# A change to a kernel

A Trainium2 kernel in raw Bass. Each change is traced through the code before it is run; then its result is given, and at the end why.

## The inputs

From the reference program:

~~~python
D_MODEL = 2048
BATCH = 1
SEQ = 256
DEPTH = 1
DEC_BATCH = 8
DEC_SEQ = 8
PAST_LEN = 2048
PAGE_SIZE = 128
N_META = 16
MIX_WIDTH = D_MODEL
GLA_WIDTH = MIX_WIDTH // 2
GLA_HEADS = 4
GLA_DV = GLA_WIDTH // GLA_HEADS
GLA_DK = GLA_DV // 2
GLA_KEY_WIDTH = GLA_HEADS * GLA_DK
GLA_RANK = 16
GLA_GATE_NORM = 16.0
GLA_CHUNK = 64
S5_WIDTH = MIX_WIDTH - GLA_WIDTH
S5_GROUP = 16
S5_GROUPS = S5_WIDTH // S5_GROUP
S5_STATE = 64
N_GROUPS = 4
EXPERTS_PER_GROUP = 8
N_EXPERTS = N_GROUPS * EXPERTS_PER_GROUP
EXPERT_HIDDEN = D_MODEL // 4
TOP_K = 2
EXPERT_BLOCK = 128
EPS = 1e-6
IN_COLS = 2 * GLA_KEY_WIDTH + 2 * GLA_WIDTH + GLA_RANK + S5_WIDTH
kernel_name = 'hymba_gla_s5_hmoe_step'
~~~

The reference program's inputs, by name, type and shape:

~~~text
x_prompt: float32 [1, 256, 2048]
x_sample: float32 [8, 8, 2048]
state_gla: float32 [1, 8, 4, 128, 256]
state_s5_re: float32 [1, 8, 64, 64]
state_s5_im: float32 [1, 8, 64, 64]
meta: float32 [16, 2048]
g_mix: float32 [1, 2048]
w_in: float32 [1, 2048, 4112]
w_gk2: float32 [1, 16, 512]
b_gk: float32 [1, 512]
g_gla: float32 [1, 4, 256]
lam_re: float32 [1, 64, 64]
lam_im: float32 [1, 64, 64]
log_dt: float32 [1, 64]
s5_b_re: float32 [1, 64, 64, 16]
s5_b_im: float32 [1, 64, 64, 16]
s5_c_re: float32 [1, 64, 16, 64]
s5_c_im: float32 [1, 64, 16, 64]
d_skip: float32 [1, 64, 16]
w_glu: float32 [1, 1024, 1024]
b_glu: float32 [1, 1024]
w_out: float32 [1, 2048, 2048]
g_ffn: float32 [1, 2048]
w_rg: float32 [1, 2048, 4]
b_rg: float32 [1, 4]
w_re: float32 [1, 4, 2048, 8]
b_re: float32 [1, 4, 8]
w_gate: float32 [1, 32, 2048, 512]
w_up: float32 [1, 32, 2048, 512]
w_down: float32 [1, 32, 512, 2048]
g_final: float32 [2048]
~~~

## The kernel

This version passes the check below. Parts that the changes do not touch are left out, as marked.

~~~python
import math
from contextlib import ExitStack
import concourse.bass as bass
from concourse import mybir
F32 = mybir.dt.float32
I32 = mybir.dt.int32
U32 = mybir.dt.uint32
BF16 = mybir.dt.bfloat16
ALU = mybir.AluOpType
ACT = mybir.ActivationFunctionType
AX = mybir.AxisListType
D = 2048
KT = D // 128
N_META, SEQ, NSEQ, DSEQ = 16, 256, 8, 8
NPRE = N_META + SEQ
NS = NSEQ * DSEQ
T = NPRE + NS
TO = SEQ + NS
XT_ROWS = T // 3
H, DK, DV = 4, 128, 256
RANK = 16
G, P, GC = 64, 64, 16
NJ = G * P // 128
CL = 32
NCP = (NPRE + CL - 1) // CL
PADT = NCP * CL - NPRE
NCS = NS // CL
NCH = NCP + NCS
# ... lines 29 to 32 left out
SLOTS = EPR * CAP
NA = 2 * TO
# ... lines 35 to 39 left out
OFF_Q, OFF_K, OFF_V, OFF_R, OFF_A, OFF_U = 0, 512, 1024, 2048, 3072, 3088
MAGIC = 1.5 * 2.0 ** 23
TWO_PI_1 = 6.28125
TWO_PI_2 = 0.0019350051879882812
TWO_PI_3 = 2.0 * math.pi - TWO_PI_1 - TWO_PI_2
BIG = 3.0e38
# ... lines 46 to 63 stand in the diff
    def __call__(self, ins):
        ins.then_inc(self.sem, 1)
        self.n += 1
    def sync(self):
        if self.n:
            self.eng.wait_ge(self.sem, self.n)
class Region:
    def __init__(self, arena, start, size):
        self.arena, self.at, self.end = arena, start, start + size
    def take(self, *shape, parts=128):
        n = int(math.prod(shape))
        a = self.arena[0:parts, self.at:self.at + n]
        self.at += n
        assert self.at <= self.end, (self.at, self.end)
        if len(shape) == 1:
            return a
        names = "abcd"[:len(shape)]
        return a.rearrange(f"p ({' '.join(names)}) -> p {' '.join(names)}", **dict(zip(names[1:], shape[1:])))
def bc(ap, axis, n):
    shape = list(ap.shape)
    assert shape[axis] == 1
    shape[axis] = n
    return ap.broadcast_to(shape)
def build(nc, A):
    ctx = ExitStack()
    with ctx:
        def sem(name):
            return ctx.enter_context(nc.semaphore(name))
        arena = ctx.enter_context(nc.sbuf_tensor("arena", [128, ARENA], F32))
        ps = ctx.enter_context(nc.psum_tensor("ps", [128, 8, 512], F32))
        SIZE_A, SIZE_B, SIZE_C, SIZE_D = 24576, 8192, 5120, 12288
        at_b = SIZE_A
        at_c = at_b + SIZE_B
# ... lines 97 to 99 left out
        E = ra.take(2, 2, 4 * T)
        E = [E[:, b].rearrange("p r (j t) -> p r j t", j=4) for b in range(2)]
# ... lines 102 to 113 left out
        wgk = ra.take(H * DK, parts=RANK)
        wa = ra.take(KT, RANK)
# ... lines 116 to 134 left out
        slot = r.take(SLOTS)
# ... lines 136 to 138 left out
        r = Region(arena, at_b + D, SIZE_B - D)
        xT = r.take(KT, SLOTS)
# ... lines 141 to 144 left out
        rt = Region(arena, at_b + SIZE_B - 1024, 1024)
        mixT = Region(arena, at_c, SIZE_C).take(16, TO)
        hnT = Region(arena, at_c, SIZE_C).take(KT, TO)
        r = Region(arena, at_c, SIZE_C)
        Os = r.take(D)
        slotB, ewtB = r.take(2, TO), r.take(2, TO)
        Wh, Wsel = r.take(2, TO), r.take(TO)
        diag = Region(arena, at_c, D).take(3, 4, 128)
        r = Region(arena, at_c, 8 * TO)
        lam_ld = r.take(2, 128, parts=NJ)
        st_ld = r.take(4, 128)
        b_ld = r.take(2, NJ * GC)
        prm = r.take(21, NJ)
# ... lines 158 to 163 stand in the diff
        at_z = r.at
        zT = r.take(8, TO)
        at_S = r.at
        S = r.take(H, DV)
        BT = r.take(2, 8, 128)
        CT = r.take(2, 8, 128)
        at_m = r.at
        hl = r.take(2, 9, NJ)
# ... lines 172 to 175 left out
        pad = Region(arena, at_z, 2560).take(2, 8, 128)
        c_ld = Region(arena, at_S, 1024).take(2, 8, P)
        r = Region(arena, at_d, 2816)
        P1, P2 = r.take(2, T), r.take(2, T)
        Gs = [r.take(2, T), r.take(2, T)]
        ets = Region(arena, at_d, 1344).take(4, 17, 16)
        hrow = Region(arena, at_d, 6144).take(3, D)
        hn = Region(arena, at_d + 6144, 6144).take(3, D)
        r = Region(arena, at_x, ARENA - at_x)
        ident = r.take(128)
        cmaskP = r.take(128)
        hmask = r.take(H)
# ... lines 188 to 194 stand in the diff
        dec = [r.take(T), r.take(T)]
        r = Region(arena, at_x2, 2688)
        Kexp = r.take(H * SPC, 128)
        Vn = [r.take(DV) for _ in range(2)]
        gffn = Region(arena, at_x2, 2688).take(D)
        gfin = Region(arena, at_x2, 2688).take(D)
        hlT = Region(arena, at_x2, 2688).take(6, 128)
        r = Region(arena, at_x2 + D, 640)
        Wr = r.take(KT, NG + NE)
        br = r.take(NG + NE)
        ssp = r.take(3, 8)
        wrg_ld = Region(arena, at_d + 6144, 64).take(KT, NG)
        wre_ld = Region(arena, at_d + 6208, 512).take(NG, KT, EPG)
# ... lines 208 to 231 left out
        logT = Region(arena, at_b + D, 2 * TO).take(2, TO, parts=NL)
        ovcmp = r.take(EPR * NOP, NE)
        ovf = r.take(EPR * NOP)
        hjunk = Region(arena, at_d + 6144 + 1024, 256).take(256)
        xss = Region(arena, at_g + 1024, 16).take(2, 3)
# ... lines 237 to 242 left out
        small_loaded = sem("small_loaded")
        s5_loaded = sem("s5_loaded")
        ldt_loaded = sem("ldt_loaded")
        c_loaded = sem("c_loaded")
        masks_made = sem("masks_made")
        ident_made = sem("ident_made")
# ... lines 249 to 254 stand in the diff
        prm_ready = sem("prm_ready")
        h0_ready = sem("h0_ready")
        dt_ready = sem("dt_ready")
# ... lines 258 to 268 left out
        scanned = sem("scanned")
        rotated = sem("rotated")
        h_used = sem("h_used")
        hl_saved = sem("hl_saved")
# ... lines 273 to 341 left out
        LATE = [HALF[j + 3] if j + 3 < NJ else HALF[-1] + 2 * (j + 4 - NJ) for j in range(NJ)]
        bu_at = {h: [j for j in range(NJ) if HALF[j] == h] for h in range(2 * len(TILES))}
        y_at = {h: [j for j in range(NJ) if LATE[j] == h] for h in range(2 * len(TILES))}
# ... lines 345 to 349 left out
        TR = [128, 128, 64]
        BU = [(2, 3), (5, 6)]
        (LR, LI, LDT, DT, X, TH, N_, R_, T1, T2, CARG, MAG, SI, CO, ABR, ABI, DEN, RDEN, FR, FI) = range(20)
        def pr(i):
            return prm[:, i, :]
        def st_count(c):
            return 2 * min(c, NCP) + 2 * SPC * max(c - NCP, 0)
# ... lines 357 to 365 stand in the diff
        def _(sp):
            w_in = A["w_in"][0].rearrange("(p k) n -> p k n", k=KT)
            w_glu = A["w_glu"][0].rearrange("(k p) n -> p k n", p=128)
            w_out = A["w_out"][0].rearrange("(k p) n -> p k n", p=128)
            xp, xs = A["x_prompt"][0], A["x_sample"].rearrange("b t d -> (b t) d")
            def load_chunk(n):
                kind, i = CHUNKS[n]
                if n >= 2:
                    k0, i0 = CHUNKS[n - 2]
                    if k0 == "out":
                        sp.wait_ge(wout_done, 3 * (i0 + 1))
                    else:
                        sp.wait_ge(proj_done, TIDX[(k0, 2 * i0 + 1)] + 1)
                if kind == "glu":
                    src, dst = w_glu[:, :, 256 * i:256 * i + 256], ring[n % 2][:, 0:2048]
                elif kind == "out":
                    src, dst = w_out[:, :, 256 * i:256 * i + 256], ring[n % 2]
                else:
# ... lines 384 to 389 stand in the diff
            sp.dma_start(xr[N_META:XT_ROWS, 0, :], xp[0:96, :]).then_inc(x_loaded[0], 16)
            sp.dma_start(xr[:, 1, :], xp[96:208, :]).then_inc(x_loaded[1], 16)
            sp.dma_start(xr[0:48, 2, :], xp[208:256, :]).then_inc(x_loaded[2], 16)
            sp.dma_start(xr[48:112, 2, :], xs).then_inc(x_loaded[2], 16)
            load_chunk(0)
            for r_, name in enumerate(("state_s5_re", "state_s5_im")):
                src = A[name][0].rearrange("b (j g) p -> (b j) (g p)", g=2)
                for m in range(2):
                    sp.dma_start(st_ld[:, 2 * r_ + m, :], src[128 * m:128 * m + 128, :]).then_inc(s5_loaded, 16)
            for r_, name in enumerate(("s5_b_re", "s5_b_im")):
                src = A[name][0].rearrange("(j g) p c -> (g p) j c", g=2)
                sp.dma_start(b_ld[:, r_, :].rearrange("p (j c) -> p j c", c=GC), src).then_inc(s5_loaded, 16)
            load_chunk(1)
# ... lines 403 to 411 stand in the diff
                          .then_inc(ss_loaded[0], 16)
                if n == CIDX[("glu", 2)]:
                    sp.wait_ge(proj_done, TIDX[("glu", 0)])
                    for s_ in range(SPC):
                        sp.dma_start(sstate[1][:, s_], A["state_gla"][0, SPC + s_].rearrange("h k v -> k h v"))\
                          .then_inc(ss_loaded[1], 16)
            def expert_weights(e, first, pieces):
                for j in pieces:
                    if j < 8:
                        src = A[("w_gate", "w_up")[j % 2]][0].rearrange("e (p k) n -> e p (k n)", k=KT)
                        src = src[bass.ds(e, 1), :, 2048 * (j // 2):2048 * (j // 2 + 1)]
                    else:
                        src = A["w_down"][0][bass.ds(e, 1), 128 * (j - 8):128 * (j - 7), :]
                    if first is not None:
                        sp.wait_ge(weights_used, 12 * first + j - 11)
                    sp.dma_start(wpiece[j], src.rearrange("e p n -> (e p) n")).then_inc(piece_loaded[j], 16)
            sp.wait_ge(st_added, 2 * st_count(NCH))
            sp.dma_start(A["new_gla_prompt"][0, 0].rearrange("h k v -> k h v"), S).then_inc(s_stored, 16)
            for i in range(2):
                sp.dma_start(A["new_gla_sample"][0, SPC * i:SPC * i + SPC].rearrange("s h k v -> k s h v"), sstate[i])\
                    .then_inc(states_stored, 16)
            for i in range(2, 8):
                load_chunk(CIDX[("out", i)])
                if i == 2:
                    sp.wait_ge(mix_gla, 2 * (NCH - 1))
                    sp.wait_ge(states_stored, 32)
# ... lines 438 to 441 left out
            sp.wait_ge(small_done, 1)
            n_over = sp.value_load(novf[0:1, 0:1], min_val=0, max_val=NOP)
            with sp.Fori(0, NOP) as o:
                with sp.If(n_over > o):
                    for i in range(EPR):
                        e = sp.value_load(ovexp[0:1, bass.ds(EPR * o + i, 1)], min_val=0, max_val=NE - 1)
                        expert_weights(e, EPR * o + (NE + i), range(12))
                sp.nop()
            outs = [A["y_prompt"][0, 0:128, :], A["y_prompt"][0, 128:256, :], A["y_sample"].rearrange("b t d -> (b t) d")]
            for t in range(3):
                sp.wait_ge(fin_ready, t + 1)
                sp.dma_start(outs[t], hn[0:TR[t], t, :]).then_inc(y_stored, 16)
            sp.wait_ge(y_stored, 48)
        @block.gpsimd
        def _(pool):
# ... lines 457 to 461 left out
                                        pattern=pattern, channel_multiplier=mult)
            st(gp.memset(ident, 1.0))
# ... lines 464 to 484 stand in the diff
                st(keep(m, [[-w, 128 // w], [0, w]], 0, 1))
            for m, w in ((hmask, CL), (hsmask, DSEQ)):
# ... lines 487 to 500 left out
            m8 = prm[:, 20, 0:8]
            par = prm[:, 20, 8:10]
# ... lines 503 to 516 left out
            def mul(o, a, b):
                st(gp.tensor_tensor(o, a, b, ALU.mult))
# ... lines 519 to 522 left out
            pool.wait_ge(prm_ready, 1)
# ... lines 524 to 617 left out
            for lvl, (tab, w) in enumerate([(Bt, 2), (Bt, 4), (Bt, 8), (At, 1), (At, 2), (At, 4), (At, 8), (At, 16)]):
                n = e2[lvl % 2]
                cmul(tuple(x.unsqueeze(2) for x in n), tuple(x.unsqueeze(2) for x in e), e, 1)
# ... lines 621 to 627 left out
            for r_ in range(2):
                pv = pad[:, r_].rearrange("p c (g x) -> p c g x", g=2)
                for g2 in range(2):
                    st(gp.tensor_scalar(pv[:, :, g2, :], c_ld[:, r_], par[:, g2:g2 + 1], 1.0 if r_ == 0 else -1.0,
                                        ALU.mult, ALU.mult))
            st.sync()
            pool.sem_inc(pad_ready, 1)
            pool.wait_ge(xn_turned, 12)
            for hf in range(2):
# ... lines 637 to 658 stand in the diff
            for r_, name in enumerate(("re", "im")):
                pool.dma_start(A[f"new_s5_{name}_prompt"].rearrange("l b (j g) p -> (l b j) (g p)", g=2),
                               hlT[0:NJ, 3 * r_, :]).then_inc(stores, 16)
                dst = A[f"new_s5_{name}_sample"].rearrange("l b (j g) p -> (l b j) (g p)", g=2)
                for m in range(2):
                    pool.dma_start(dst[128 * m:128 * m + 128, :], hlT[:, 3 * r_ + 1 + m, :]).then_inc(stores, 16)
            pool.wait_ge(st_added, 2 * st_count(NCH))
            pool.wait_ge(mix_s5, 8)
            pool.wait_ge(s_stored, 16)
            pool.dma_start(hrow[:, 0, :], A["x_prompt"][0, 0:128, :]).then_inc(res_loaded, 16)
            pool.dma_start(hrow[:, 1, :], A["x_prompt"][0, 128:256, :]).then_inc(res_loaded, 16)
            pool.dma_start(hrow[0:NS, 2, :], A["x_sample"].rearrange("b t d -> (b t) d")).then_inc(res_loaded, 16)
            pool.wait_ge(stores, 6 * 16)
            pool.dma_start(gffn, A["g_ffn"].broadcast_to([128, D])).then_inc(ffn_loaded, 16)
            pool.dma_start(wrg_ld, A["w_rg"][0].rearrange("(p k) g -> p k g", k=KT)).then_inc(ffn_loaded, 16)
            pool.dma_start(wre_ld, A["w_re"][0].rearrange("g (p k) e -> p g k e", k=KT)).then_inc(ffn_loaded, 16)
            pool.dma_start(br[:, 0:NG], A["b_rg"].broadcast_to([128, NG])).then_inc(ffn_loaded, 16)
            pool.dma_start(br[:, NG:], A["b_re"].rearrange("l g e -> l (g e)").broadcast_to([128, NE])).then_inc(ffn_loaded, 16)
            pool.wait_ge(ffn_loaded, 80)
            gp.tensor_copy(Wr[:, :, 0:NG], wrg_ld).then_inc(wr_ready, 1)
            for g_ in range(NG):
                gp.tensor_copy(Wr[:, :, NG + EPG * g_:NG + EPG * g_ + EPG], wre_ld[:, g_]).then_inc(wr_ready, 1)
# ... lines 681 to 706 left out
            pool.dma_start(gfin, A["g_final"].rearrange("(a d) -> a d", a=1).broadcast_to([128, D])).then_inc(gfin_loaded, 16)
# ... lines 708 to 711 left out
            for m in range(1, NROUND):
                pool.wait_ge(row_known, m)
                pool.wait_ge(x_turned, 4 * m)
                pool.indirect_dma_start(out=xrow, out_offset=None, in_=hn_rows,
                                        in_offset=bass.IndirectOffsetOnAxis(ap=rowid, axis=0),
                                        bounds_check=TO - 1, oob_is_err=False).then_inc(rows_loaded, 16)
        @block.scalar
        def _(act):
# ... lines 720 to 725 stand in the diff
                st(sc.activation(warm, ident[0:1, 0:1], func))
            load_table(ACT.Sqrt)
            def square(t):
# ... lines 729 to 737 left out
            root(1)
            square(2)
            root(2)
# ... lines 741 to 749 stand in the diff
            sc.activation(h0.rearrange("p r b j -> p (r b j)"), ps[:, 7, :], ACT.Copy).then_inc(h0_ready, 1)
            act.wait_ge(arg_ready, 2)
            sc.activation(pr(MAG), pr(X), ACT.Exp).then_inc(trig_ready, 1)
            sc.activation(pr(SI), pr(R_), ACT.Sin).then_inc(trig_ready, 1)
            sc.activation(pr(CO), pr(CARG), ACT.Sin).then_inc(trig_ready, 1)
            def turn_copies(k):
                dst = (BT, CT)[k]
                for i in range(4):
                    act.wait_ge(pad_turned, 4 * k + i + 1)
                    out = dst[:, i // 2, 4 * (i % 2):4 * (i % 2) + 4, :].rearrange("p c x -> p (c x)")
                    sc.activation(out, ps[:, TB[k][i], :], ACT.Copy).then_inc((bt_ready, ct_ready)[k], 1)
            def decay(j):
# ... lines 762 to 764 left out
                if j >= 2:
                    act.wait_ge(scanned, 2 * (j - 1))
                sc.activation(dec[j % 2], s5mask, ACT.Copy, scale=prm[:, MAG, j:j + 1]).then_inc(dec_ready, 1)
            def keep_last(j):
                act.wait_ge(rotated, 2 * (j + 1))
                sc.activation(hl[:, :, :, j], h_last(Q1[j % 2]), ACT.Copy).then_inc(hl_saved, 1)
            def evacuate(p):
                kind, i = TILES[p]
                act.wait_ge(proj_done, p + 1)
                src = ps[:, p % 2, 0:T]
                if kind == "u":
                    sc.activation(uT[:, i, :], src, ACT.Copy).then_inc(proj_read, 1)
                elif kind == "a":
                    act.wait_ge(xn_turned, 12)
                    sc.activation(aT, ps[0:RANK, p % 2, 0:T], ACT.Copy).then_inc(proj_read, 1)
                elif kind in "qkv":
                    if kind == "v" and i == 0:
                        act.wait_ge(xn_turned, 12)
                    if kind == "v":
                        h_, dst = i // 2, vT[:, i % 2].rearrange("p c (h i) -> p c h i", i=CL)
                    else:
                        h_, dst = i, qT if kind == "q" else kT
                    scale = DK ** -0.5 if kind == "q" else 1.0
                    st(sc.activation(dst[:, 0, h_, PADT:CL], src[:, 0:N_META], ACT.Copy, scale=scale))
                    sc.activation(dst[:, 1:, h_, :], src[:, N_META:].rearrange("p (c i) -> p c i", i=CL), ACT.Copy,
# ... lines 790 to 795 stand in the diff
                elif kind == "r":
                    sc.activation(rT[:, i, :], src[:, 0:TO], ACT.Silu).then_inc(proj_read, 1)
                else:
                    if i >= 2:
                        act.wait_ge(mix_s5, i - 1)
                    sc.activation(glu_t[i % 2], src[:, 0:TO], ACT.Sigmoid, bias=bglu[:, i:i + 1]).then_inc(proj_read, 1)
            def gates():
                act.wait_ge(rotated, 2 * NJ)
                act.wait_ge(proj_read, TIDX[("gk", 3)] + 1)
# ... lines 805 to 816 left out
            def copy_v(c):
                act.wait_ge(front_done, c + 1)
                if c >= 2:
                    act.wait_ge(st_done, st_count(c - 1))
                sc.activation(Vn[c % 2], ps[:, 4, 0:DV], ACT.Copy).then_inc(v_copied, 1)
            def read_o(c):
                if c >= 1:
                    act.wait_ge(o_done, c)
                    st(sc.activation(junk, ps[:, 6, 0:DV], ACT.Square, accum_out=gss[:, c - 1:c]))
                    sc.activation(o_all[:, c - 1, :], ps[:, 6, 0:DV], ACT.Copy).then_inc(o_read, 1)
# ... lines 827 to 833 stand in the diff
                if p == PAD_C_TILE:
                    turn_copies(1)
                for h_ in (2 * p, 2 * p + 1):
                    for j in bu_at[h_]:
                        decay(j)
                    for j in y_at[h_]:
                        keep_last(j)
                if p == TIDX[("r", 6)]:
# ... lines 842 to 850 stand in the diff
                evacuate(p)
                if TILES[p] == ("glu", 6):
                    act.wait_ge(o_rstd, 1)
                    scale_o(range(5))
                if TILES[p] == ("glu", 7):
# ... lines 856 to 863 stand in the diff
                              ACT.Copy).then_inc(hl_copied, 1)
            load_table(ACT.Sqrt)
            for i in range(8):
# ... lines 867 to 874 left out
            for n in range(12):
                t, g_ = n // 4, n % 4
                act.wait_ge(hn_turned, n + 1)
                sc.activation(hnT[:, 4 * g_:4 * g_ + 4, 128 * t:128 * t + TR[t]],
                              ps[:, XB[n % 4], 0:4 * TR[t]].rearrange("p (k t) -> p k t", k=4), ACT.Copy).then_inc(hnT_ready, 1)
            load_table(ACT.Exp)
            act.wait_ge(logits_done, 1)
            sc.activation(logT[:, 1], ps[64:64 + NL, 7, 0:TO], ACT.Copy).then_inc(logitsT_ready, 1)
# ... lines 883 to 886 left out
            def expert(m, i, inputs):
# ... lines 888 to 897 left out
                for x in range(2):
                    sc.activation(Os[CAP * i:CAP * i + CAP, 512 * x:512 * x + 512],
                                  ps[CAP * x:CAP * x + CAP, 6 + i % 2, :], ACT.Copy).then_inc(out_a, 1)
# ... lines 901 to 931 left out
        @block.vector
        def _(dve):
# ... lines 934 to 939 left out
                dve.wait_ge(xn_sqrt, t + 1)
                ve.reciprocal(xss[0:XT_ROWS, 1, t:t + 1], v).then_inc(xn_rstd, 1)
# ... lines 942 to 947 stand in the diff
            root_inverse(2)
            scale(2)
            dve.wait_ge(gmix_loaded, 16)
            for n in range(12):
                t, g = n // 4, n % 4
                dve.wait_ge(xn_turned, n + 1)
                ve.tensor_tensor(xnT[:, 4 * g:4 * g + 4, XT_ROWS * t:XT_ROWS * t + XT_ROWS],
                                 ps[:, XB[n % 4], 0:4 * XT_ROWS].rearrange("p (k t) -> p k t", k=4),
                                 bc(gmix[:, 4 * g:4 * g + 4].unsqueeze(2), 2, XT_ROWS), ALU.mult).then_inc(xn_ready, 1)
            dve.wait_ge(arg_ready, 1)
            ve.reciprocal(pr(RDEN), pr(DEN)).then_inc(dt_ready, 1)
            def tables(c):
                e = E[c % 2]
                if c >= 2:
                    dve.wait_ge(rotated, 8 * (c - 1))
                a = [bc(At[:, r_, 4 * c:4 * c + 4, :].unsqueeze(3), 3, 16) for r_ in range(2)]
                b = [bc(Bt[:, r_, 4 * c:4 * c + 4, :].unsqueeze(2), 2, 17) for r_ in range(2)]
                if c:
                    dve.wait_ge(scanned, 8 * c - 4)
# ... lines 967 to 974 left out
                for r_ in range(2):
                    st(ve.tensor_copy(e[:, r_, :, NPRE:T].rearrange("p j (s t) -> p j s t", t=DSEQ),
                                      bc(e[:, r_, :, 0:DSEQ].unsqueeze(2), 2, NSEQ)))
                st.sync()
            def forward(j):
                c, q = j // 4, j % 4
                cs, sn = (bc(E[c % 2][:, r_:r_ + 1, q, :], 1, 2) for r_ in range(2))
                bu = ps[:, BU[j % 2][0]:BU[j % 2][1] + 1, 0:T]
                if j:
                    dve.wait_ge(scanned, 2 * j)
                st.sync()
                dve.wait_ge(bu_done, 2 * (j + 1))
                st(ve.tensor_tensor(P1, cs, bu, ALU.mult))
                ve.tensor_tensor(P2, sn, bu, ALU.mult).then_inc(bu_read, 1)
                st.sync()
                dve.wait_ge(bu_read, j + 1)
                st(ve.tensor_tensor(P1[:, 0], P1[:, 0], P2[:, 1], ALU.add))
                st(ve.tensor_tensor(P1[:, 1], P1[:, 1], P2[:, 0], ALU.subtract))
                st.sync()
                first = P1[:, :, NPRE:T:DSEQ]
                st(ve.tensor_tensor(first, first, ah0[:, :, j, :], ALU.add))
                dve.wait_ge(dec_ready, j + 1)
                if j >= 2:
                    dve.wait_ge(rotated, 2 * (j - 1))
                st.sync()
# ... lines 1000 to 1007 stand in the diff
            tables(0)
            for j in range(NJ):
# ... lines 1010 to 1015 stand in the diff
            def flat(x):
                return x.rearrange("p c h i -> p (c h i)")
            dve.wait_ge(proj_read, TIDX[("gk", 3)] + 1)
# ... lines 1019 to 1021 left out
            st(ve.scalar_tensor_tensor(out=flat(bG), in0=flat(bG), scalar=0.0, in1=flat(en), op0=ALU.min, op1=ALU.subtract))
# ... lines 1023 to 1037 left out
            dve.wait_ge(rotated, 2 * NJ)
# ... lines 1039 to 1044 left out
            ve.tensor_tensor(bp, bc(lastp, 2, CL), bp, ALU.subtract).then_inc(gate_b, 1)
            ve.tensor_tensor(bs, bc(lasts, 2, DSEQ), bs, ALU.subtract).then_inc(gate_b, 1)
# ... lines 1047 to 1051 left out
            def front(c):
# ... lines 1053 to 1056 left out
                if c == 0:
                    dve.wait_ge(hl_saved, NJ)
# ... lines 1059 to 1070 left out
            def add_states(c):
                n = 2 * SPC if c >= NCP else 2
                for i in range(n):
                    dve.wait_ge(st_done, st_count(c) + i + 1)
                    for x in range(2):
                        src = ps[:, 2 + i % 2, 256 * x:256 * x + 256]
                        if c < NCP:
                            h_ = 2 * i + x
                            dst, dcol = S[:, h_], eb[:, c, h_, CL - 1:CL]
                        else:
                            s_, h_ = i // 2, 2 * (i % 2) + x
                            dst = sstate[c - NCP][:, s_, h_]
                            dcol = eb[:, c, h_, DSEQ * s_ + DSEQ - 1:DSEQ * s_ + DSEQ]
# ... lines 1084 to 1087 left out
                        ve.scalar_tensor_tensor(out=dst, in0=dst, scalar=dcol, in1=src, op0=ALU.mult, op1=ALU.add)\
                          .then_inc(st_added, 1)
            def gate_s5(c):
                dve.wait_ge(proj_read, TIDX[("glu", c)] + 1)
                dve.wait_ge(z_ready, 1)
                ve.tensor_tensor(mixT[:, 8 + c, :], glu_t[c % 2], zT[:, c, :], ALU.mult).then_inc(mix_s5, 1)
# ... lines 1094 to 1102 stand in the diff
            gate_s5(5)
            dve.wait_ge(o_sqrt, 2)
            ve.reciprocal(gss[:, 16:16 + NCH - 1], g10).then_inc(o_rstd, 1)
            dve.wait_ge(proj_read, TIDX[("r", 7)] + 1)
            st(ve.tensor_tensor(rT, rT, bc(ggla.unsqueeze(2), 2, TO), ALU.mult))
            gate_s5(6)
            gate_s5(7)
            st.sync()
            for c in range(NCH - 1):
                for hf in range(2):
                    n = 2 * c + hf
                    dve.wait_ge(o_turned, n + 1)
                    dst = mixT[:, hf:8:2, CL * c:CL * c + CL]
                    ve.tensor_tensor(dst, ps[:, XB[n % 4], 0:128].rearrange("p (h i) -> p h i", i=CL),
# ... lines 1117 to 1147 left out
            ve.tensor_tensor(logT[:, 0], logT[:, 1], ps[0:NL, 7, 0:TO], ALU.add).then_inc(logitsT_ready, 1)
# ... lines 1149 to 1160 left out
            ve.tensor_tensor(x4, Lg[:, :, 0:NG], bc(gmx[:, :, 0:1], 2, NG), ALU.subtract).then_inc(ex_in, 1)
# ... lines 1162 to 1178 left out
            ve.tensor_tensor(x1, v8[:, :, 1:2], v8[:, :, 0:1], ALU.subtract).then_inc(ex_in, 1)
# ... lines 1180 to 1247 left out
            def to_diagonals():
                for t in range(3):
                    for k in range(4):
                        src = (destf, ewt)[k // 2][0:TR[t], t, k % 2:k % 2 + 1]
                        ve.tensor_scalar(diag[0:TR[t], t, k, 0:TR[t]], ident[0:TR[t], 0:TR[t]], src, None, ALU.mult)\
                            .then_inc(diag_ready, 1)
            def spread_copies():
                for i, dst in enumerate((slotB, ewtB)):
                    dve.wait_ge(spread_done, i + 1)
                    ve.tensor_copy(dst, ps[:, 4 + 2 * i:6 + 2 * i, 0:TO]).then_inc(spread_copied, 1)
# ... lines 1258 to 1316 left out
            def select(m):
                if not (isinstance(m, int) and m == 0):
                    dve.wait_ge(p_ready, 3 * m)
                    ve.tensor_scalar(slot, slot, float(SLOTS), None, ALU.add).then_inc(p_step, 1)
                    dve.wait_ge(p_step, m)
                for t in range(3):
                    ve.tensor_scalar(Psel[:, t], slot, destf[:, t, 0:1], None, ALU.is_equal).then_inc(p_half, 1)
# ... lines 1324 to 1364 left out
        @block.tensor
        def _(pe):
            te = nc.tensor
# ... lines 1368 to 1375 stand in the diff
                if n >= 4:
                    pe.wait_ge(xn_ready, n - 3)
                for k in range(4):
                    mm = te.transpose(ps[:, XB[n % 4], XT_ROWS * k:XT_ROWS * k + XT_ROWS],
                                      xr[:, t, 4 * g + k:D:KT], ident[0:XT_ROWS, 0:XT_ROWS])
                mm.then_inc(xn_turned, 1)
                if n == 11:
                    pe.wait_ge(s5_loaded, 16 * 6)
                    for m in range(4):
                        mm = te.transpose(ps[:, 7, 128 * m:128 * m + 128], st_ld[:, m, :], ident)
                    mm.then_inc(prm_turned, 1)
# ... lines 1387 to 1408 left out
            def s5_out(j):
                c, q = j // 4, j % 4
                cols_ = slice(32 * q, 32 * q + 32)
                pe.wait_ge(rotated, 2 * (j + 1))
# ... lines 1413 to 1419 left out
                mm.then_inc(h_used, 1)
            def gla_front(c):
                f = FB[c % 2]
                if c == 0:
                    pe.wait_ge(gates_ready, 3)
                    pe.wait_ge(y_read, 8)
                    pe.wait_ge(masks_made, 2)
                if c >= 1:
                    pe.wait_ge(v_copied, c)
                if c >= 2:
                    pe.wait_ge(front_ready, 2 * (c - 1))
                for hf in range(2):
                    te.transpose(ps[:, 4, 128 * hf:128 * hf + 128], vT[:, hf, c, :], ident)
                te.transpose(ps[:, f, 256:384], chunk_view(kT[:, c]), ident)
                te.matmul(ps[:, f, 384:512], chunk_view(en[:, c]), chunk_view(qT[:, c]), start=True, stop=True)\
                  .then_inc(front_done, 1)
            def gla_back(c):
                sample = c >= NCP
                pe.wait_ge(v_copied, c + 1)
                pe.wait_ge(front_ready, 2 * (c + 1))
                if c >= 2:
                    pe.wait_ge(o_read, c - 1)
                if c >= 1:
                    pe.wait_ge(st_added, 2 * st_count(c))
                if sample:
                    pe.wait_ge(ss_loaded[c - NCP], 16 * SPC)
                if c:
                    te.matmul(ps[:, 6, 0:DV], PTm[c % 2], Vn[c % 2], start=True, stop=False, skip_group_check=True)
                    for s_ in range(SPC if sample else 1):
                        for h_ in range(H):
                            rows = slice(CL * h_, CL * h_ + CL)
                            lhs = qexp[:, h_, s_, :] if sample else qT[:, c, h_, :]
                            rhs = sstate[c - NCP][:, s_, h_] if sample else S[:, h_]
                            last = s_ == (SPC if sample else 1) - 1
                            mm = te.matmul(ps[rows, 6, 0:DV], lhs, rhs, start=False, stop=last, skip_group_check=True)
                    mm.then_inc(o_done, 1)
                n = 2 * SPC if sample else 2
                for i in range(n):
                    if i >= 2:
                        pe.wait_ge(st_added, 2 * (st_count(c) + i - 1))
                    for x in range(2):
                        if sample:
                            m = (2 * (i % 2) + x) * SPC + i // 2
                        else:
                            m = 2 * i + x
# ... lines 1465 to 1479 stand in the diff
                if n is not None and i % 2 == 0:
                    pe.wait_ge(ring_loaded[n % 2], 16 * (n // 2 + 1))
# ... lines 1482 to 1488 stand in the diff
                for k in range(kt):
                    if k == (kt // 2 if kt > 1 else 0):
                        for j in bu_at[2 * p + 1]:
# ... lines 1492 to 1499 stand in the diff
                        for j in y_at[2 * p]:
                            s5_out(j)
                    out = ps[:, p % 2, 0:T]
                    if kind == "a":
                        mm = te.matmul(ps[0:RANK, p % 2, 0:T], wa[:, k, :], xnT[:, k, :], start=(k == 0), stop=(k == kt - 1))
                    elif kind == "gk":
                        mm = te.matmul(out, wgk[:, DK * i:DK * i + DK], aT, start=True, stop=True)
                    else:
                        w = ring[n % 2][:, 0:256 * kt].rearrange("p (k n) -> p k n", n=256)[:, k, 128 * (i % 2):128 * (i % 2) + 128]
                        x = zT[:, k, :] if kind == "glu" else xnT[:, k, N_META:T] if kind == "r" else xnT[:, k, :]
                        o = out if kind not in ("r", "glu") else out[:, 0:TO]
                        mm = te.matmul(o, w, x, start=(k == 0), stop=(k == kt - 1))
                mm.then_inc(proj_done, 1)
            pe.wait_ge(hl_saved, NJ)
            pe.wait_ge(st_added, 2 * st_count(NCH))
            for r_ in range(2):
                te.transpose(ps[0:NJ, 2 + r_, 0:128], hl[:, r_, 0, :], ident)
                for m in range(2):
                    mm = te.transpose(ps[:, 2 + r_, 128 + 128 * m:256 + 128 * m],
# ... lines 1519 to 1521 left out
            for c in range(NCH - 1):
                pe.wait_ge(o_scaled, c + 1)
                for hf in range(2):
# ... lines 1525 to 1527 left out
                    te.transpose(ps[:, XB[n % 4], 0:128], o_all[:, c, 128 * hf:128 * hf + 128], ident).then_inc(o_turned, 1)
            pe.wait_ge(mix_s5, 8)
            pe.wait_ge(mix_gla, 2 * (NCH - 1))
# ... lines 1531 to 1547 left out
            for n in range(12):
                t, g_ = n // 4, n % 4
# ... lines 1550 to 1720 left out
~~~

## The check

Each version is built for the chip and then run in the instruction-level simulator with its race detector on. The run must end, and the outputs must be finite and agree with the reference within bounds. A version can fail by a data race, a semaphore race, a deadlock, NaN or inf, wrong values, a read of memory that it has not written, or a refusal by the build. The simulator fills memory that was never written with NaN and refuses most reads of bytes that still belong to an earlier tile.

## Change 1, to the kernel above

~~~diff
--- before.py
+++ after.py
@@ -46,18 +46,19 @@
 NO_ROW = 4096
 ARENA = 53188
 TILES = ([("u", c) for c in range(8)] + [("a", 0)] + [("q", h) for h in range(4)] + [("k", h) for h in range(4)]
-         + [("v", m) for m in range(8)] + [("gk", h) for h in range(4)] + [("r", m) for m in range(8)]
-         + [("glu", c) for c in range(8)])
+         + [("v", m) for m in range(8)] + [("r", m) for m in range(3)] + [("gk", h) for h in range(4)]
+         + [("r", m) for m in range(3, 8)] + [("glu", c) for c in range(8)])
 TIDX = {t: i for i, t in enumerate(TILES)}
 CHUNKS = ([("u", i) for i in range(4)] + [("q", i) for i in range(2)] + [("k", i) for i in range(2)]
           + [("v", i) for i in range(4)] + [("r", i) for i in range(4)] + [("glu", i) for i in range(4)]
           + [("out", i) for i in range(8)])
 CIDX = {c: i for i, c in enumerate(CHUNKS)}
 COL0 = {"u": OFF_U, "q": OFF_Q, "k": OFF_K, "v": OFF_V, "r": OFF_R}
-GLA_TILE0 = TIDX[("r", 2)]
+GLA_FRONT = [2 * TIDX[("r", 5)] + c for c in range(6)] + [2 * TIDX[("glu", c)] for c in range(5)]
+GLA_BACK = [f + 1 for f in GLA_FRONT]
 PAD_B_TILE, PAD_C_TILE = 3, 6
 def s5_half_steps():
-    return [2 * PAD_C_TILE - 1 + (j * 17) // 16 for j in range(NJ)]
+    return [2 * PAD_C_TILE - 1 + (j * 20) // 16 for j in range(NJ)]
 class Steps:
     def __init__(self, eng, sem):
         self.eng, self.sem, self.n = eng, sem, 0
@@ -158,6 +159,10 @@
         r = Region(arena, at_c + 8 * TO, 8 * TO)
         Bt = r.take(2, NJ, 16)
         At = r.take(2, NJ, 17)
+        r = Region(arena, at_c + 8 * TO, 512)
+        vec_ld = r.take(128, parts=28)
+        ldt_ld = r.take(2, parts=NJ)
+        ldt_x = r.take(2, P, parts=NJ)
         r = Region(arena, at_d, SIZE_D)
         eb = r.take(NCH, H, CL)
         en = r.take(NCH, H, CL)
@@ -188,7 +193,9 @@
         hsmask = r.take(H * SPC)
         gmix = r.take(KT)
         warm = r.take(1, parts=1)
+        at_vec = r.at
         ggla, dsk, bgk, bglu = r.take(8), r.take(8), r.take(H), r.take(8)
+        vecs = arena[:, at_vec:at_vec + 28]
         at_x2 = r.at
         Q1 = [r.take(2, T), r.take(2, T)]
         Q2 = r.take(2, T)
@@ -249,6 +256,9 @@
         pool_steps, act_steps, dve_steps = sem("pool_steps"), sem("act_steps"), sem("dve_steps")
         xn_scaled = [sem(f"xn_scaled{t}") for t in range(3)]
         lam_loaded = sem("lam_loaded")
+        vec_loaded = sem("vec_loaded")
+        ldt_spread = sem("ldt_spread")
+        vec_ready = sem("vec_ready")
         xn_turned = sem("xn_turned")
         xn_ready = sem("xn_ready")
         prm_turned = sem("prm_turned")
@@ -357,9 +367,9 @@
         def h_last(ap):
             return ap[:, :, NPRE - 1:T:DSEQ]
         hn_rows = nc.dram_tensor("hn_rows", (TO, D), F32, kind="Internal").ap()
-        block = ctx.enter_context(nc.Block())
         def gate_up(i):
             return ps[:, 1, 256 * (i % 2):256 * (i % 2) + 256].rearrange("p (k x t) -> p k x t", k=2, x=4)
+        block = ctx.enter_context(nc.Block())
         def chunk_view(ap):
             return ap.rearrange("p h i -> p (h i)")
         @block.sync
@@ -384,6 +394,7 @@
                     c0 = COL0[kind] + 256 * i
                     src, dst = w_in[:, :, c0:c0 + 256], ring[n % 2]
                 sp.dma_start(dst.rearrange("p (k n) -> p k n", n=256), src).then_inc(ring_loaded[n % 2], 16)
+            sp.dma_start(ldt_ld, A["log_dt"][0].rearrange("(j g) -> j g", g=2)).then_inc(ldt_loaded, 16)
             for r_, name in enumerate(("lam_re", "lam_im")):
                 sp.dma_start(lam_ld[:, r_, :], A[name][0].rearrange("(j g) p -> j (g p)", g=2)).then_inc(lam_loaded, 16)
             sp.dma_start(xr[0:N_META, 0, :], A["meta"]).then_inc(x_loaded[0], 16)
@@ -403,9 +414,11 @@
             for r_, name in enumerate(("s5_c_re", "s5_c_im")):
                 src = A[name][0].rearrange("(c g) x p -> (g x) c p", g=8)
                 sp.dma_start(c_ld[:, r_], src).then_inc(c_loaded, 16)
+            sp.dma_start(wgk, A["w_gk2"][0]).then_inc(small_loaded, 16)
+            sp.dma_start(wa, w_in[:, :, OFF_A:OFF_A + RANK]).then_inc(small_loaded, 16)
             for n in range(2, CIDX[("out", 2)]):
                 load_chunk(n)
-                if n == CIDX[("r", 0)]:
+                if n == CIDX[("r", 3)]:
                     sp.wait_ge(rotated, 2 * NJ)
                     for s_ in range(SPC):
                         sp.dma_start(sstate[0][:, s_], A["state_gla"][0, s_].rearrange("h k v -> k h v"))\
@@ -464,21 +477,6 @@
             st(keep(ident, [[-1, 128]], 0, 1))
             st.sync()
             keep(ident, [[1, 128]], 0, -1).then_inc(ident_made, 1)
-            with nc.allow_non_contiguous_dma(reason="short per-channel vectors"):
-                vecs = [
-                    (ggla, A["g_gla"][0].rearrange("h (m p) -> p (h m)", p=128)),
-                    (dsk, A["d_skip"][0].rearrange("(c g) x -> (g x) c", g=8)),
-                    (bgk, A["b_gk"][0].rearrange("(h p) -> p h", p=128)),
-                    (bglu, A["b_glu"][0].rearrange("(c p) -> p c", p=128)),
-                    (wgk, A["w_gk2"][0]),
-                    (wa, A["w_in"][0].rearrange("(p k) n -> p k n", k=KT)[:, :, OFF_A:OFF_A + RANK]),
-                ]
-                ldt = A["log_dt"][0].rearrange("(j g) -> g j", g=2)
-                for g2 in range(2):
-                    pool.dma_start(prm[64 * g2:64 * g2 + 64, LDT, :], ldt[g2:g2 + 1, :].broadcast_to([64, NJ]))\
-                        .then_inc(ldt_loaded, 16)
-                for dst, src in vecs:
-                    pool.dma_start(dst, src).then_inc(small_loaded, 16)
             for m, w in ((cmaskP, CL), (cmaskS, DSEQ)):
                 st(gp.memset(m, 1.0))
                 st(keep(m, [[1, 128]], 0, -1))
@@ -637,22 +635,6 @@
                 st(gp.memset(vT[:, hf, 0, :].rearrange("p (h i) -> p h i", i=CL)[:, :, 0:PADT], 0.0))
             st.sync()
             pool.sem_inc(masks_made, 1)
-            for j in range(NJ):
-                c, q = j // 4, j % 4
-                cs, sn = (bc(E[c % 2][:, r_:r_ + 1, q, :], 1, 2) for r_ in range(2))
-                g_, q1 = Gs[j % 2], Q1[j % 2]
-                pool.wait_ge(scanned, 2 * (j + 1))
-                if j >= 2:
-                    pool.wait_ge(h_used, j - 1)
-                    pool.wait_ge(hl_saved, j - 1)
-                if j:
-                    pool.wait_ge(rotated, 2 * j)
-                st.sync()
-                mul(q1, cs, g_)
-                mul(Q2, sn, g_)
-                st.sync()
-                gp.tensor_tensor(q1[:, 0], q1[:, 0], Q2[:, 1], ALU.subtract).then_inc(rotated, 1)
-                gp.tensor_tensor(q1[:, 1], q1[:, 1], Q2[:, 0], ALU.add).then_inc(rotated, 1)
             pool.wait_ge(pad_turned, 8)
             gp.memset(S, 0.0).then_inc(masks_made, 1)
             pool.wait_ge(hl_copied, 2)
@@ -720,6 +702,10 @@
             sc = nc.scalar
             st = Steps(act, act_steps)
             act.dma_start(gmix, A["g_mix"][0].rearrange("(p k) -> p k", k=KT)).then_inc(gmix_loaded, 16)
+            act.dma_start(vec_ld[0:8], A["g_gla"][0].rearrange("h (m p) -> (h m) p", p=128)).then_inc(vec_loaded, 16)
+            act.dma_start(vec_ld[8:16], A["d_skip"][0].rearrange("(c g) x -> c (g x)", g=8)).then_inc(vec_loaded, 16)
+            act.dma_start(vec_ld[16:20], A["b_gk"][0].rearrange("(h p) -> h p", p=128)).then_inc(vec_loaded, 16)
+            act.dma_start(vec_ld[20:28], A["b_glu"][0].rearrange("(c p) -> c p", p=128)).then_inc(vec_loaded, 16)
             act.wait_ge(ident_made, 1)
             def load_table(func):
                 st.sync()
@@ -741,9 +727,10 @@
             act.wait_ge(xn_rstd, 2)
             sc.activation(xr[:, 1, :], xr[:, 1, :], ACT.Copy, scale=xss[0:XT_ROWS, 1, 1:2]).then_inc(xn_scaled[1], 1)
             act.wait_ge(prm_turned, 1)
-            sc.activation(prm[:, LR:LI + 1, :], ps[:, 4, 0:2 * NJ].rearrange("p (a j) -> p a j", a=2), ACT.Copy)\
+            sc.activation(prm[:, LR:LDT + 1, :], ps[:, 4, 0:3 * NJ].rearrange("p (a j) -> p a j", a=3), ACT.Copy)\
               .then_inc(prm_ready, 1)
-            act.wait_ge(ldt_loaded, 32)
+            sc.activation(vecs, ps[:, 4, 3 * NJ:3 * NJ + 28], ACT.Copy).then_inc(vec_ready, 1)
+            act.wait_ge(prm_ready, 1)
             sc.activation(pr(DT), pr(LDT), ACT.Exp).then_inc(dt_ready, 1)
             act.wait_ge(prm_turned, 2)
             act.wait_ge(xn_turned, 12)
@@ -790,6 +777,7 @@
                                   scale=scale).then_inc(proj_read, 1)
                 elif kind == "gk":
                     act.wait_ge(scanned, 2 * NJ)
+                    act.wait_ge(vec_ready, 1)
                     st(sc.activation(bG[:, 0, i, PADT:CL], src[:, 0:N_META], ACT.Identity, bias=bgk[:, i:i + 1]))
                     sc.activation(bG[:, 1:, i, :], src[:, N_META:].rearrange("p (c i) -> p c i", i=CL), ACT.Identity,
                                   bias=bgk[:, i:i + 1]).then_inc(proj_read, 1)
@@ -827,7 +815,6 @@
             def scale_o(chunks):
                 for c in chunks:
                     sc.activation(o_all[:, c, :], o_all[:, c, :], ACT.Copy, scale=gss[:, 16 + c:17 + c]).then_inc(o_scaled, 1)
-            assert GLA_TILE0 + NCH - 1 == TIDX[("glu", 4)]
             for p in range(len(TILES)):
                 if p == PAD_B_TILE:
                     turn_copies(0)
@@ -842,9 +829,12 @@
                     act.wait_ge(y_read, 8)
                     sc.activation(zT.rearrange("p c t -> p (c t)"), zT.rearrange("p c t -> p (c t)"),
                                   ACT.Gelu_apprx_tanh).then_inc(z_ready, 1)
-                c = p - GLA_TILE0
-                if 0 <= c < NCH:
-                    copy_v(c)
+                for h_ in (2 * p, 2 * p + 1):
+                    for c in range(NCH):
+                        if GLA_BACK[c] == h_:
+                            read_o(c)
+                        if GLA_FRONT[c] == h_:
+                            copy_v(c)
                 if TILES[p] == ("glu", 5):
                     act.wait_ge(o_sqrt, 1)
                     sc.activation(gss[:, 0:NCH - 1], gss[:, 0:NCH - 1], ACT.Sqrt).then_inc(o_sqrt, 1)
@@ -856,8 +846,6 @@
                     scale_o(range(5, NCH - 1))
                 if TILES[p] == ("gk", 3):
                     gates()
-                if 0 <= c < NCH:
-                    read_o(c)
             for i in range(2):
                 act.wait_ge(hl_turned, i + 1)
                 sc.activation(hlT[:, 3 * i:3 * i + 3, :], ps[:, 2 + i, 0:384].rearrange("p (a b) -> p a b", b=128),
@@ -942,6 +930,8 @@
             def scale(t):
                 dve.wait_ge(xn_rstd, t + 1)
                 ve.tensor_scalar(xr[:, t, :], xr[:, t, :], xss[0:XT_ROWS, 1, t:t + 1], None, ALU.mult).then_inc(xn_scaled[t], 1)
+            dve.wait_ge(ldt_loaded, 16)
+            ve.tensor_copy(ldt_x, bc(ldt_ld.unsqueeze(2), 2, P)).then_inc(ldt_spread, 1)
             root_inverse(0)
             scale(0)
             root_inverse(1)
@@ -1000,8 +990,24 @@
                 for r_ in range(2):
                     ve.tensor_tensor_scan(Gs[j % 2][:, r_], dec[j % 2], P1[:, r_], 0.0, ALU.mult, ALU.add)\
                       .then_inc(scanned, 1)
+            def rotate_back(j):
+                c, q = j // 4, j % 4
+                cs, sn = (bc(E[c % 2][:, r_:r_ + 1, q, :], 1, 2) for r_ in range(2))
+                g_, q1 = Gs[j % 2], Q1[j % 2]
+                dve.wait_ge(scanned, 2 * (j + 1))
+                if j >= 2:
+                    dve.wait_ge(h_used, j - 1)
+                    dve.wait_ge(hl_saved, j - 1)
+                if j:
+                    dve.wait_ge(rotated, 2 * j)
+                st(ve.tensor_tensor(q1, cs, g_, ALU.mult))
+                st(ve.tensor_tensor(Q2, sn, g_, ALU.mult))
+                st.sync()
+                ve.tensor_tensor(q1[:, 0], q1[:, 0], Q2[:, 1], ALU.subtract).then_inc(rotated, 1)
+                ve.tensor_tensor(q1[:, 1], q1[:, 1], Q2[:, 0], ALU.add).then_inc(rotated, 1)
             def read_y(c):
                 dve.wait_ge(h_used, 4 * (c + 1))
+                dve.wait_ge(vec_ready, 1)
                 ve.scalar_tensor_tensor(out=zT[:, c, :], in0=uT[:, c, N_META:T], scalar=dsk[:, c:c + 1],
                                         in1=ps[:, YB[c % 2], 0:TO], op0=ALU.mult, op1=ALU.add).then_inc(y_read, 1)
             dve.wait_ge(tables_ready, 1)
@@ -1010,6 +1016,7 @@
                 if j % 4 == 2 and j < NJ - 4:
                     tables(j // 4 + 1)
                 forward(j)
+                rotate_back(j)
                 if j % 4 == 2 and j >= 6:
                     read_y(j // 4 - 1)
             read_y(7)
@@ -1094,9 +1101,9 @@
             for c in range(NCH):
                 front(c)
                 add_states(c)
-                p = GLA_TILE0 + c
-                if p < len(TILES) and TILES[p][0] == "glu":
-                    gate_s5(TILES[p][1])
+                kind, i = TILES[GLA_FRONT[c] // 2]
+                if kind == "glu":
+                    gate_s5(i)
             dve.wait_ge(o_read, NCH - 1)
             g10 = gss[:, 0:NCH - 1]
             ve.tensor_scalar(g10, g10, 1.0 / DV, EPS, ALU.mult, ALU.add).then_inc(o_sqrt, 1)
@@ -1368,8 +1375,11 @@
             pe.wait_ge(ident_made, 1)
             pe.wait_ge(lam_loaded, 32)
             for r_ in range(2):
-                mm = te.transpose(ps[:, 4, NJ * r_:NJ * r_ + NJ], lam_ld[:, r_, :], ident[0:NJ, 0:NJ])
-            mm.then_inc(prm_turned, 1)
+                te.transpose(ps[:, 4, NJ * r_:NJ * r_ + NJ], lam_ld[:, r_, :], ident[0:NJ, 0:NJ])
+            pe.wait_ge(ldt_spread, 1)
+            te.transpose(ps[:, 4, 2 * NJ:3 * NJ], ldt_x.rearrange("j g p -> j (g p)"), ident[0:NJ, 0:NJ])
+            pe.wait_ge(vec_loaded, 64)
+            te.transpose(ps[:, 4, 3 * NJ:3 * NJ + 28], vec_ld, ident[0:28, 0:28]).then_inc(prm_turned, 1)
             for n in range(12):
                 t, g = n // 4, n % 4
                 pe.wait_ge(xn_scaled[t], 1)
@@ -1465,15 +1475,18 @@
                         mm = te.matmul(ps[:, 2 + i % 2, 256 * x:256 * x + 256], Kexp[:, m, :], Vn[c % 2],
                                        start=True, stop=True)
                     mm.then_inc(st_done, 1)
-            slot = 0
+            def gla_half(h_):
+                for c in range(NCH):
+                    if GLA_BACK[c] == h_:
+                        gla_back(c)
+                    if GLA_FRONT[c] == h_:
+                        gla_front(c)
             for p, (kind, i) in enumerate(TILES):
                 if p == PAD_B_TILE:
                     turn_pad(0)
                 if p == PAD_C_TILE:
                     turn_pad(1)
-                c = p - GLA_TILE0
-                if 0 <= c < NCH:
-                    gla_front(c)
+                gla_half(2 * p)
                 if p >= 2:
                     pe.wait_ge(proj_read, p - 1)
                 n = CIDX[(kind, i // 2)] if kind in ("u", "q", "k", "v", "r", "glu") else None
@@ -1482,7 +1495,7 @@
                 if kind == "glu" and i == 0:
                     pe.wait_ge(z_ready, 1)
                 if kind in ("a", "gk"):
-                    pe.wait_ge(small_loaded, 6 * 16)
+                    pe.wait_ge(small_loaded, 2 * 16)
                 kt = 8 if kind == "glu" else 1 if kind == "gk" else KT
                 if kind == "gk":
                     pe.wait_ge(proj_read, TIDX[("a", 0)] + 1)
@@ -1492,8 +1505,7 @@
                             s5_in(j)
                         for j in y_at[2 * p + 1]:
                             s5_out(j)
-                        if 0 <= c < NCH:
-                            gla_back(c)
+                        gla_half(2 * p + 1)
                     if k == 0:
                         for j in bu_at[2 * p]:
                             s5_in(j)
~~~

### Trace

**Step 1. The diff by hunk.**
- Constants: `gk` tiles move behind `r0..r2`; `GLA_FRONT`/`GLA_BACK` are in half-tiles; S5 spacing goes from 17/16 to 20/16.
- Arena: `vec_ld`, `ldt_ld`, `ldt_x` overlay `Bt`; `vecs` spans `ggla..bglu`.
- Semaphores: `vec_loaded`, `ldt_spread`, `vec_ready` are new. `block` moves past a helper.
- SP: loads `ldt_ld`, `wgk`, `wa`; the first `sstate` load moves to chunk `("r", 3)`.
- Pool: vector DMAs and the rotation loop go.
- ACT: four vector DMAs, a wider `prm` copy, a `vecs` copy, `gk` waits `vec_ready`, `read_o`/`copy_v` go by half.
- DVE: spreads `ldt`, gains `rotate_back(j)`, `read_y` waits `vec_ready`, `gate_s5` follows `GLA_FRONT`.
- PE: two more transposes into bank 4, `gla_half`, `small_loaded` count 32.

**Step 2. Staging space.** `NJ = 32`. The overlay takes 128 + 2 + 128 = 258 of 512 floats, inside `Bt` (1024 floats). `vecs` is 8+8+4+8 = 28 columns, taken consecutively from `at_vec`. The order `vec_ld[0:8]`, `[8:16]`, `[16:20]`, `[20:28]` matches `ggla, dsk, bgk, bglu`. `(c g) x -> c (g x)` transposed is the old `(g x) c`; `g_gla`, `b_gk` and `b_glu` agree likewise.

**Step 3. Can `Bt` be written while staging is read?** The pool has `pool.wait_ge(prm_ready, 1)` before its derived-table work. `prm_ready` follows `prm_turned >= 1`, now on the last transpose, which reads `vec_ld`. The Trainium skill's tensor engine page says matmuls complete in program order, so `ldt_x` has been read too. `ldt_ld` was read before `ldt_spread`. That part closes.

**Step 4. Values of `log_dt`.** `ldt_x[j, g, p] = ldt_ld[j, g]`; flattening and transposing puts group g on partitions 64g..64g+63, as the removed DMAs did. Columns 64:96 of bank 4 land in `prm` row 2 = `LDT` under `a=3`. The DT `Exp` waits `prm_ready`. `ldt_loaded` reaches 16 with one DMA, and `vec_loaded` 4·16 = 64.

**Step 5. Bank 4 after `prm_ready`: can PE overwrite columns 96:124 before the `vecs` copy reads them?** `XB`, `TB` and `YB` are left out. The `vecs` copy is followed on ACT, a strict FIFO, by the DT `Exp`, whose `dt_ready` feeds the parameter chain. The S5 work on PE needs tables and later ACT copies (`h0_ready`, `bt_ready`). A later PE write to bank 4 that is not ordered behind the `vecs` copy could collide; the printed lines show none: the transposes in `gla_front`, which name bank 4, come after its wait `y_read >= 8`, and `read_y` waits `vec_ready`.

**Step 6. Readers of `vecs`.** ACT waits `vec_ready` at the first `gk`, before `bglu`. DVE waits it in `read_y`, before `dsk`, and `ggla` is used later on DVE. All covered. `wgk` and `wa` give 2·16 to `small_loaded`, matching the `a`/`gk` wait.

**Step 7. `rotate_back` hazards.** `Gs[j%2]` is read after `scanned >= 2(j+1)`. It is rewritten in `forward(j+2)`, which waits `rotated >= 2(j+1)`. `Q1[j%2]` waits `h_used` and `hl_saved >= j-1`, so `s5_out(j-2)` and `keep_last(j-2)` are over. `Q2` waits `rotated >= 2j`. The products pass `st.sync()` before being combined. `tables(c)` waits `rotated >= 8(c-1)`; at j = 4c-2 the count will reach 8c-4, so it is met, and E's old readers are done.

**Step 8. Does in-order DVE now deadlock?** `HALF[j] = 11 + 20j//16`: 11, 12, 13, 14, 16, ... 49. `LATE[j] = HALF[j+3]`, then 51, 53, 55.
- `rotate_back(2)` needs `s5_out(0)`, at half 14 after `s5_in(3)`. The latter needs at most bank pair 1, read in `forward(1)`, already done.
- Middle, j = 16: `s5_out(14)` is at `HALF[17]` = 32 and needs rotation 14. `keep_last(14)` has the same need. ACT's `decay(17)` waits `scanned >= 32`, scans 0..15, done.
- `read_y(c)` at j = 4c+6 needs `s5_out(j-3)`, at `HALF[j]`.
- Last: `rotate_back(31)` needs `s5_out(29)` at half 51; `read_y(7)` needs half 55, tile 27 (`r2`). The first `gk` is tile 28 and waits `scanned >= 64`, reachable.

No cycle appears.

**Step 9. SP ring.** Chunk `("r", 1)` holds r2 and r3 (tiles 27 and 32). `s5_out(31)` is in tile 27, so a `rotated` wait before that load would have been risky; it now sits after chunk 15. That chunk's load waits `proj_done >= 33`, tile 32. By then rotations 0..31 have been consumed by PE. The r3 weights stay in the ring until tile 32 ends.

**Step 10. GLA halves.** r5 is tile 34, so fronts are 68..73, then 74, 76, 78, 80, 82: eleven = `NCH`. Backs are each one later. Half 69 gives `gla_back(0)` then `gla_front(1)`. Half 71: `gla_back(2)` needs `v_copied` 3 and `o_read` 1, both produced by ACT at half 70. ACT's `read_o(2)` waits `o_done` 2, issued in that same PE half. These precede `evacuate(35)`, while PE in tile 35 needs only `proj_read` 34. At half 74, `gla_back(5)` needs `copy_v(5)` from tile 36.
Half 75: `gla_back(6)`; then DVE's `gate_s5(0)` waits for tile 37's evacuation. `gla_back(7)` in tile 38 comes later. The end: `read_o(10)` in tile 41 gives `o_read` 10, before `("glu", 5)`.

**Step 11. The removed pool loop.** Its waits were `scanned`, `h_used`, `hl_saved`, `rotated`. `memset(S)` now runs early. `S` lies on `c_ld`, read by the pool itself before `pad_ready`; `xn_turned >= 12` and `pad_turned >= 8` are awaited. `P1..Gs` end at `at_d+2688`, whereas `S` starts at `at_d+2816+2560`. The later `hlT` store still waits `hl_copied`, behind PE's `hl_saved` wait.

**Step 12. Early `r` evacuations.** r0..r2 write `rT` before ACT has waited for `rotated >= 64`. If `rT` lay on E or `uT`, this would race. The placement of `rT` is left out. E, `xnT`, `uT`, q, k, v, `rT`, `aT`, `wgk`, `wa` sum to 22736 floats of region A's 24576, so separate places are possible. This stays open, without evidence of a fault.

**Step 13. Weighing.** No certain fault is found. The riskiest new access is `rotate_back` writing `q1`, closed by `dve.wait_ge(h_used, j - 1)` and `dve.wait_ge(hl_saved, j - 1)`. The residue is the unseen home of `rT` and the bank 4 reuse; a failure would most likely be a race there. The forecast is a pass.

Verdict before the run: it passes the check (chance of passing: 77 in 100).

### Result

The version passed the check. It also gave the right result on a Trainium2 chip.

## Why change 1 passed

A near version deadlocked:

~~~text
DeadlockException: Deadlock detected!
simulate(): machine quiescent with 22 timeline(s) still parked — deadlock:
  core 0 I-1080: parked on SemWait { wait: SyncWait { sync_type: semaphore, id: 146, ant_name: Some("scanned"), wait_mode: sem_ge_imm, wait_value: Some(2), wait_reg: None }, receive_overhead_ns: 8 }
  core 0 I-1790: parked on SemWait { wait: SyncWait { sync_type: semaphore, id: 146, ant_name: Some("scanned"), wait_mode: sem_ge_imm, wait_value: Some(2), wait_reg: None }, receive_overhead_ns: 11 }
[cut]
~~~

From that version to this one:

~~~diff
--- before.py
+++ after.py
@@ -980,4 +980,15 @@
                 dve.wait_ge(bu_read, j + 1)
                 st(ve.tensor_tensor(P1[:, 0], P1[:, 0], P2[:, 1], ALU.add))
+                st(ve.tensor_tensor(P1[:, 1], P1[:, 1], P2[:, 0], ALU.subtract))
+                st.sync()
+                first = P1[:, :, NPRE:T:DSEQ]
+                st(ve.tensor_tensor(first, first, ah0[:, :, j, :], ALU.add))
+                dve.wait_ge(dec_ready, j + 1)
+                if j >= 2:
+                    dve.wait_ge(rotated, 2 * (j - 1))
+                st.sync()
+                for r_ in range(2):
+                    ve.tensor_tensor_scan(Gs[j % 2][:, r_], dec[j % 2], P1[:, r_], 0.0, ALU.mult, ALU.add)\
+                      .then_inc(scanned, 1)
             def rotate_back(j):
                 c, q = j // 4, j % 4
@@ -995,16 +1006,4 @@
                 ve.tensor_tensor(q1[:, 0], q1[:, 0], Q2[:, 1], ALU.subtract).then_inc(rotated, 1)
                 ve.tensor_tensor(q1[:, 1], q1[:, 1], Q2[:, 0], ALU.add).then_inc(rotated, 1)
-                st(ve.tensor_tensor(P1[:, 1], P1[:, 1], P2[:, 0], ALU.subtract))
-                st.sync()
-                first = P1[:, :, NPRE:T:DSEQ]
-                st(ve.tensor_tensor(first, first, ah0[:, :, j, :], ALU.add))
-                dve.wait_ge(dec_ready, j + 1)
-                if j >= 2:
-                    dve.wait_ge(rotated, 2 * (j - 1))
-                st.sync()
-                for r_ in range(2):
-                    ve.tensor_tensor_scan(Gs[j % 2][:, r_], dec[j % 2], P1[:, r_], 0.0, ALU.mult, ALU.add)\
-                      .then_inc(scanned, 1)
-                rotate_back(j)
             def read_y(c):
                 dve.wait_ge(h_used, 4 * (c + 1))
@@ -1018,4 +1017,5 @@
                     tables(j // 4 + 1)
                 forward(j)
+                rotate_back(j)
                 if j % 4 == 2 and j >= 6:
                     read_y(j // 4 - 1)
~~~

Moving the rotation from Pool to DVE puts both sides of `scanned` on one in-order queue. `rotate_back(j)` opens with `dve.wait_ge(scanned, 2 * (j + 1))`, and DVE itself must raise that count. It holds because `forward(j)` ends with the two `ve.tensor_tensor_scan(...)` calls, each with `.then_inc(scanned, 1)`, and the loop calls `rotate_back(j)` only afterwards.

The near version shows what this prevents. There `forward` stopped after the first add on `P1[:, 0]`. The scans stood inside `rotate_back`, behind its own `scanned` wait, and the loop called only `forward(j)`. The only call to `rotate_back` was inside itself, so no scan was issued and `scanned` stayed at 0.

Both printed instructions park on `scanned` with value 2. They are likely DVE's `dve.wait_ge(scanned, 2 * j)` in `forward(1)` and ACT's `act.wait_ge(scanned, 2 * (j - 1))` in `decay(2)`; the message names no engine.

The deciding rule comes from the code: a wait at the head of a queue needs an increment that does not stand behind it. The remaining cross-engine waits also resolve: `rotate_back(j)` needs `h_used >= j - 1`, and `s5_out(j - 2)` comes no later than the half of `s5_in(j + 1)`, except in the tail, where `rotate_back(31)` needs `s5_out(29)` at half 51.

The trace in hindsight. The forecast was right. Step 8 decided it: it recounted `HALF`, `LATE` and the cross-engine waits correctly. It took the order of scans before `rotate_back` for granted and never quoted the scans, which is exactly where the near version broke.

Step 9 is false in "so a `rotated` wait before that load would have been risky". Rotation 31 needs `s5_out(29)`, at half 51 in tile 25, whose weights are chunk `("r", 0)`; `s5_out(31)` in tile 27 does not gate `rotated`.

Step 12 is false for `r2` in "r0..r2 write `rT` before ACT has waited for `rotated >= 64`". `keep_last(31)` runs at half 55, in tile 27, and waits `rotated >= 64` before `evacuate(27)`. Only `r0` and `r1` are evacuated before that wait.

Steps 5 and 12 rested on left-out lines (`XB`, `TB`, `YB`, the place of `rT`). The simulator's pass shows no race seen there in its run; the correct chip run is separate evidence and proves no ordering.

To carry over. When a stage moves onto the engine that also produces its input, check that every increment its opening wait needs is issued earlier on that queue, and that the stage is actually called after the producer; then run the cross-engine waits for the first, middle and last trips.
